# A change to a kernel

A Trainium2 kernel in raw Bass. Each change is traced through the code before it is run; then its result is given, and at the end why.

## The inputs

From the reference program:

~~~python
D_MODEL = 1024
BATCH = 1
SEQ = 256
DEPTH = 2
EPS = 1e-6
CONV_WIDTH = 4
LRU_WIDTH = D_MODEL // 2
LRU_BLOCKS = 8
LRU_BLOCK = LRU_WIDTH // LRU_BLOCKS
LRU_C = 8.0
ATT_HEAD_DIM = 64
ATT_Q_HEADS = (D_MODEL // 2) // ATT_HEAD_DIM
ATT_KV_HEADS = 2
ATT_GROUPS = ATT_Q_HEADS // ATT_KV_HEADS
ATT_Q_WIDTH = ATT_Q_HEADS * ATT_HEAD_DIM
ATT_KV_WIDTH = ATT_KV_HEADS * ATT_HEAD_DIM
WINDOW = 128
ROPE_THETA = 10000.0
EVEN_IN_COLS = 2 * LRU_WIDTH + ATT_Q_WIDTH + 2 * ATT_KV_WIDTH
EVEN_MIX_WIDTH = LRU_WIDTH + ATT_Q_WIDTH
D_FF_DENSE = 2816
GDN_HEADS = 8
GDN_HEAD_DIM = 128
GDN_WIDTH = GDN_HEADS * GDN_HEAD_DIM
GDN_CHUNK = 64
ODD_IN_COLS = 4 * GDN_WIDTH + 2 * GDN_HEADS
N_EXPERTS = 8
TOP_K = 2
D_FF_EXPERT = 3584
N_EVEN = (DEPTH + 1) // 2
N_ODD = DEPTH // 2
HEAD_DIM = 64
N_HEADS = D_MODEL // HEAD_DIM
HEADS_A = (N_HEADS * 3) // 8
HEADS_B = N_HEADS // 4
HEADS_C = N_HEADS - HEADS_A - HEADS_B
D_A = HEADS_A * HEAD_DIM
D_B = HEADS_B * HEAD_DIM
CONV_A_WIDTH = 31
def setup_inputs(seed=0):
    out = dict(first_inputs(seed))
    for name, value in second_inputs(seed + 1).items():
        if name != "x":
            out[name + "_2"] = value
    return out
def setup_inputs(seed=0):
    import zlib
    import numpy as np
    out = dict(_drawn_inputs(seed))
    spreads = {}
    factors = {'e_k_norm': 7.249}
    for name, (base, spread) in spreads.items():
        noise = np.random.default_rng([zlib.crc32(name.encode()), seed]).standard_normal(out[name].shape)
        drawn = base * np.exp(spread * noise) if base else spread * noise
        out[name] = jnp.asarray(drawn.astype(out[name].dtype))
    for name, factor in factors.items():
        out[name] = (out[name] * factor).astype(out[name].dtype)
    return out
~~~

## The kernel

This version passes the check below. Parts that the changes do not touch are left out, as marked.

~~~python
from contextlib import ExitStack
import numpy as np
import concourse.bass as bass
from concourse import mybir
F32 = mybir.dt.float32
F32R = mybir.dt.float32r
I32 = mybir.dt.int32
ALU = mybir.AluOpType
ACT = mybir.ActivationFunctionType
AX = mybir.AxisListType
P = 128
SEQ, D = 256, 1024
NT = SEQ // P
KT = D // P
HALF = 512
# ... lines 16 to 20 left out
HQ, HKV, DH = 8, 2, 64
# ... lines 22 to 25 left out
FU = 256
NU = DFF // FU
PIECE = KT * FU
GH = 8
NLEV = 7
NE, FE = 8, 3584
FC = 512
NC = FE // FC
# ... lines 34 to 75 left out
def place(nc, ctx, w):
    m = Place()
    def sb(name, width, dt=F32):
        return ctx.enter_context(nc.sbuf_tensor(name, [P, width], dt))
    def cut(t, at, *dims):
        n = 1
        for d in dims:
            n *= d
        ap = t[:, at:at + n]
        if len(dims) == 2:
            return ap.rearrange("p (a b) -> p a b", b=dims[1])
        if len(dims) == 3:
            return ap.rearrange("p (a b c) -> p a b c", b=dims[1], c=dims[2])
        return ap
    m.w = w
    m.sig = Signals(nc, ctx)
    m.ps = [ctx.enter_context(nc.psum_tensor(f"bank{i}", [P, HALF], F32)) for i in range(8)]
# ... lines 93 to 108 left out
    m.q_int = sb("q_int", 2, I32)
    with nc.sbuf_tensor("mslot3", [P, KT * HALF], F32) as mslot3, nc.sbuf_tensor("xn", [P, NT * D], F32) as xn, \
            nc.sbuf_tensor("xT", [P, KT * SEQ], F32) as xT:
        m.mslot.append(mslot3)
# ... lines 113 to 120 stand in the diff
    f0 = R - 3 * PIECE
    m.splits = {u: i for i, u in enumerate((1, 4, 6, 7, 9))}
    rows = m.xn.rearrange("p t d -> p (t d)")
    m.diag, m.scales = rows[:, 0:SEQ], rows[:, SEQ:2 * SEQ]
    m.fslot = [m.scr(f0 + i * PIECE, PIECE) for i in range(3)]
    m.whi = [sb(f"weights_hi{i}", PIECE, F32R) for i in range(3)]
    m.wlo = [sb(f"weights_lo{i}", PIECE, F32R) for i in range(3)]
# ... lines 128 to 133 stand in the diff
    pe.matmul(out, stationary[0], moving[1], start=False, stop=False)
    return pe.matmul(out, stationary[1], moving[0], start=False, stop=stop)
def mix_blocks(w):
    def cols(t, a, b):
# ... lines 138 to 159 left out
def block_used(eng, m, i):
    eng.wait_ge(m.sig[f"m_used{i % 4}"], i // 4 + 1)
def block_in(pe, m, i):
    pe.wait_ge(m.sig[f"m_in{i % 4}"], 16 * (i // 4 + 1))
def ffn_piece(kind, u):
    if isinstance(u, int) and u == 0 and kind != "down":
        return {"gate": 0, "up": 1}[kind]
    if isinstance(u, int) and u == NU - 1 and kind == "down":
        return 3 * NU - 1
    return 3 * u + {"gate": -1, "down": 3, "up": 1}[kind]
KINDS = {"gate": 0, "up": 1, "down": 2}
SWAPPED = 3
ROW_SCALE = 6
def ffn_load(sp, m, v, w_gate, w_up, w_down, ahead):
    s = m.sig
    g = w_gate.rearrange("(k p) f -> p k f", p=P)
    up = w_up.rearrange("(k p) f -> p k f", p=P)
    dn = w_down.rearrange("(k p) n -> p k n", p=P)
    inner = lambda i: m.fslot[i].rearrange("p (k f) -> p k f", k=KT)
    def free(kind, u):
        if isinstance(u, int) and u == 0:
            if v > 0:
                sp.wait_ge(s["f_lo"], 3 * NU * (v - 1) + ffn_piece(kind, NU - 1) + 1)
        elif isinstance(u, int):
            sp.wait_ge(s["f_lo"], 3 * NU * v + ffn_piece(kind, u - 1) + 1)
        elif kind == "down":
            sp.wait_ge(s["f_lo"], 3 * NU * v + 3 * u + 1)
        else:
            sp.wait_ge(s["f_lo"], 3 * NU * v + 3 * u - {"gate": 3, "up": 1}[kind])
    def gate(u):
        free("gate", u)
        sp.dma_start(inner(0), g[:, :, bass.ds(u * FU, FU)]).then_inc(s["f_gin"], 16)
    def up_(u):
        free("up", u)
        sp.dma_start(inner(1), up[:, :, bass.ds(u * FU, FU)]).then_inc(s["f_uin"], 16)
    def down(u):
        free("down", u)
        sp.dma_start(m.fslot[2].rearrange("p (k n) -> p k n", n=D),
                     dn[:, bass.ds(u * (FU // P), FU // P), :]).then_inc(s["f_din"], 16)
    gate(0)
    up_(0)
    gate(1)
    down(0)
    up_(1)
    for u, block in enumerate(ahead, 1):
        gate(u + 1)
        down(u)
        load_block(sp, m, block)
        up_(u + 1)
    with sp.Fori(1 + len(ahead), NU - 1) as u:
        gate(u + 1)
        down(u)
        up_(u + 1)
    down(NU - 1)
def add_residual(dve, m, t, half, psum, scale=None):
    r = m.res[:, t, half * HALF:(half + 1) * HALF]
    if scale is None:
        last = dve.tensor_tensor(r, psum[:, :], r, ALU.add)
    else:
        last = dve.scalar_tensor_tensor(r, psum[:, :], scale, r, ALU.mult, ALU.add)
# ... lines 220 to 229 left out
    bank = k // 2 + {0: 0, AFTER_EXPERTS: 3}.get(u, 2)
# ... lines 231 to 240 left out
def norm_scale(dve, m, u, t):
# ... lines 242 to 244 left out
    cols = slice(0, D) if t == 0 else slice(0, HALF)
    dve.tensor_scalar(m.xn[:, t, cols], m.res[:, t, cols], m.rstd[t], None, ALU.mult).then_inc(m.sig["n_xn_d"], 1)
def ffn_entry_dve(dve, m, u, gain, v, scale):
    s = m.sig
    for k in range(KT):
        dve.wait_ge(s["n_xh"], KT // 2 * m.splits[u] + k // 2 + 1)
        dve.scalar_tensor_tensor(m.xl[:, k, :], turned(m, u, k),
                                 gain[:, k:k + 1], m.xh[:, k, :], ALU.mult, ALU.subtract).then_inc(s["n_xl"], 1)
# ... lines 253 to 258 left out
        last = dve.tensor_scalar(m.diag[:, t * P:(t + 1) * P], m.c["ident"], m.rstd[t], None, ALU.mult)
# ... lines 260 to 289 left out
    act.activation(m.part1, m.ss1a, ACT.Copy, scale=1.0 / D, bias=EPS)
# ... lines 291 to 307 left out
    act.activation(m.part1, m.ss1a, ACT.Copy, scale=1.0 / D, bias=EPS)
    for k in range(KT):
        act.wait_ge(s["n_tr"], rows_turned(m, u) + k // 2 + 1)
        last = act.activation(m.xh[:, k, :], turned(m, u, k), ACT.Copy, scale=gain[:, k:k + 1])
# ... lines 312 to 319 left out
def norm_act(act, m, u, gain):
# ... lines 321 to 323 left out
    act.activation(m.xn[:, 1, HALF:D], m.res[:, 1, HALF:D], ACT.Copy, scale=m.rstd[1]).then_inc(s["n_xn_a"], 1)
# ... lines 325 to 331 left out
def norm_pe(pe, m, u, t):
# ... lines 333 to 336 left out
    rows = m.res if raw else m.xn
# ... lines 338 to 347 left out
        last = pe.transpose(turned(m, u, k)[:, t * P:(t + 1) * P], rows[:, t, k * P:(k + 1) * P], m.c["ident"])
        if t == 1 and k % 2 == 1:
            last.then_inc(s["n_tr"], 1)
def xT_in(pe, m, u, k):
    n = scaled(m, u)
    side = "n_xT_d" if k // 2 % 2 == 0 else "n_xT_a"
    pe.wait_ge(m.sig[side], 4 * n + k // 4 * 2 + k % 2 + 1)
# ... lines 355 to 357 left out
        for half in range(2):
# ... lines 359 to 372 left out
    for half in range(2):
# ... lines 374 to 379 left out
    for half in range(2):
        block_used(dve, m, i + half)
        add_residual(dve, m, 1, half, m.ps[banks[2 + half]])
def ffn_pe(pe, m, v, u_in, u_out):
    s, at = m.sig, v * NU
    def parts(i, n):
        return [t[i][:, :].rearrange("p (k n) -> p k n", n=n) for t in (m.whi, m.wlo)]
    def split_in(kind, u, side="f_lo"):
        pe.wait_ge(s[side], 3 * at + ffn_piece(kind, u) + 1)
    def inner(kind, u, bank, done, arriving=False):
        hi, lo = parts(ffn_place(v, kind, u), FU)
        tiles = range(FU // P)
        cols = lambda j: slice(j * P, (j + 1) * P)
        def wide(j, k):
            both = m.x2[:, k].rearrange("p i t -> p (i t)")
            pe.matmul(m.ps[bank + j][:, :], hi[:, k, cols(j)], both, start=(k == 0), stop=False)
        def narrow(j):
            for k in range(KT):
                last = pe.matmul(m.ps[bank + j][:, 0:SEQ], lo[:, k, cols(j)], m.xh[:, k, :],
                                 start=False, stop=(k == KT - 1))
            last.then_inc(s[done], 1)
        if arriving:
            for k in range(KT):
                pe.wait_ge(s["n_xl"], KT * m.splits[u_in] + k + 1)
                for j in tiles:
                    wide(j, k)
            split_in(kind, u)
            for j in tiles:
                narrow(j)
            return
        for j in tiles:
            for k in range(KT):
                wide(j, k)
            if j == 0:
                split_in(kind, u)
            narrow(j)
# ... lines 416 to 425 left out
    def down_part(u, t, half, first, final):
        hi, lo = parts(ffn_place(v, "down", NU - 1 if final else None), D)
        hh, hl = ffn_hidden(m, last=final)
        cols, tok = slice(half * HALF, (half + 1) * HALF), slice(t * P, (t + 1) * P)
# ... lines 430 to 434 left out
    def down(u, first=False):
        split_in("down", u)
        pe.wait_ge(s["f_h"], u + at + 1)
        for t in range(NT):
            for half in range(2):
                last = down_part(u, t, half, first, False)
        last.then_inc(s["f_ddone"], 1)
# ... lines 442 to 446 left out
    down(0, first=True)
# ... lines 448 to 456 left out
    for t, half in ((0, 0), (0, 1), (1, 0)):
# ... lines 458 to 460 left out
    for half in range(2):
        down_part(NU - 1, 0, half, False, True).then_inc(s["f_out"], 1)
    for half in range(2):
        if half == 1:
            down_part(NU - 2, 1, half, False, False)
        last = down_part(NU - 1, 1, half, False, True)
# ... lines 467 to 472 left out
def ffn_hidden(m, last):
    if last:
        x2 = m.x2.rearrange("p k i t -> p (k i t)")
# ... lines 476 to 480 left out
    gate = 1 if v == SWAPPED else 0
# ... lines 482 to 505 left out
    dve.tensor_tensor(m.wlo[to][:, :], m.fslot[i], m.whi[to][:, :], ALU.subtract).then_inc(m.sig["f_lo"], 1)
# ... lines 507 to 509 left out
    halves = [slice(j * SEQ, (j + 1) * SEQ) for j in range(FU // P)]
# ... lines 511 to 513 left out
        for j, cols in enumerate(halves):
# ... lines 515 to 546 left out
    f.silu, f.h, f.glow, f.ulow = (flat[:, i * HALF:(i + 1) * HALF] for i in range(4))
# ... lines 548 to 552 left out
    halves = [slice(j * SEQ, (j + 1) * SEQ) for j in range(FU // P)]
    def gate(u):
        for j, cols in enumerate(halves):
# ... lines 556 to 563 left out
    def hidden(u, last=False):
        hh, hl = (flat(t) for t in ffn_hidden(m, last))
        for j, cols in enumerate(halves):
            dve.wait_ge(s["f_ucopy"], 2 * (u + at) + j + 1)
            dve.tensor_tensor(f.ulow[:, cols], m.ps[2 + j][:, 0:SEQ], f.ulow[:, cols], ALU.add)
        dve.drain().then_inc(s["f_usum"], 2)
        dve.wait_ge(s["f_silu"], u + at + 1)
        dve.tensor_tensor(f.h, f.ulow, f.silu, ALU.mult)
        dve.drain()
        if not last and not (v == 0 and isinstance(u, int) and u == 0):
            dve.wait_ge(s["f_ddone"], u + at)
        dve.tensor_copy(hh, f.h)
        dve.drain()
        dve.tensor_tensor(hl, f.h, hh, ALU.subtract).then_inc(s["f_h"], 1)
# ... lines 578 to 593 left out
    for half in range(2):
# ... lines 595 to 639 left out
    e.aa, e.th, e.hh = (m.scr(i * 1024, LT, SEQ) for i in range(4, 7))
# ... lines 641 to 662 left out
    for part in (range(KT // 2), range(KT // 2, KT)):
# ... lines 664 to 697 left out
        rows = slice((h % 2) * DH, (h % 2 + 1) * DH)
# ... lines 699 to 703 left out
        last = score(0, h, 4 + h % 2, (h // 2) * P)
    last.then_inc(s["e_sc"], 1)
    for h in range(HQ):
        last = score(1, h, (6, 2)[h // 4] + h % 2, (h // 2 % 2) * 2 * P)
# ... lines 708 to 713 left out
    for bank, name in ((0, "w_a"), (2, "w_i")):
# ... lines 715 to 720 left out
        last = pe.transpose(m.ps[6 + h // 4][:, (h % 4) * P:(h % 4 + 1) * P], e.p0[:, h, :], c["ident"])
# ... lines 722 to 746 left out
    def out(t, half, ks, start=False, stop=False):
# ... lines 748 to 753 left out
    for half in range(2):
        block_in(pe, m, B_EVEN + 4 + half)
        out(0, half, range(LT, KT), start=True)
    pe.wait_ge(s["e_dve"], E_DVE["od", 1])
    for half in range(2):
        out(1, half, range(LT, KT), start=True)
    pe.wait_ge(s["e_dve"], E_DVE["ylru", 1])
    for half in range(2):
        out(0, half, range(LT), stop=True).then_inc(s["o_done"], 1)
# ... lines 763 to 769 left out
    act.activation(e.lexp, e.lmag, ACT.Exp, scale=-1.0).then_inc(s["e_act"], 1)
# ... lines 771 to 785 left out
    for bank, out, bias, wait in ((0, e.rg, "b_a", 1), (2, e.gi, "b_i", 2)):
# ... lines 787 to 797 left out
    for i, bank in ((3, 0), (5, 2)):
# ... lines 799 to 855 left out
        last = dve.tensor_copy(e.kd[:, t].rearrange("p h (a d) -> p h a d", a=2), bc(k, 2, 2))
# ... lines 857 to 898 left out
        last = dve.scalar_tensor_tensor(p0[:, b], m.ps[4 + b][:, :].rearrange("p (a k) -> p a k", a=4), DH ** -0.5,
                                        bc(c["window"][:, P:2 * P], 1, 4), ALU.mult, ALU.add)
    last.then_inc(s["e_dve"], 1)
    lowest(0)
    for half in range(2):
# ... lines 904 to 945 left out
    o.S, o.tmp = pair(14336)
# ... lines 947 to 955 left out
    o.v.update(ssq=o.v["x"], sdq=o.v["neg"], f=o.v["mag"], rb=o.v["ex"], br=o.v["z"], kdf=o.v["z2"], f2=o.v["sp"])
# ... lines 957 to 960 left out
def heads4(bank):
    return bank[:, :].rearrange("p (h e) -> p h e", h=4)
# ... lines 963 to 965 left out
    bank = 0 if name in RING[0] else 1
    return bank, RING[bank].index(name)
def ring_free(pe, m, name):
    bank, n = ring(name)
# ... lines 970 to 973 left out
    bank, n = ring(name)
# ... lines 975 to 991 left out
    def project(name, parts=(0, 1)):
# ... lines 993 to 1005 left out
    def gate(n, parts=(0, 1)):
        t, half = n // 2, n % 2
        i = B_ODD + 6 + half
        for part in parts:
# ... lines 1010 to 1017 left out
    def turn(name, src, t, heads):
        bank = ring_free(pe, m, name)
        for h in heads:
            last = pe.transpose(bank[:, (h % 4) * P:(h % 4 + 1) * P], src[:, h, tok(t)], c["ident"])
        last.then_inc(filled(m, name), 1)
    for k in range(1, NLEV):
        last = pe.transpose(at(6 + (k - 1) // 4, k - 1), c["level"][:, k * P:(k + 1) * P], c["ident"])
# ... lines 1025 to 1143 left out
        last = pe.matmul(at(2 + h // 4, h), o.KD[:, h, :], o.U[0][:, h, :], start=True, stop=True)
# ... lines 1145 to 1149 left out
        last = pe.matmul(at(2 + h // 4, h), o.kT[:, h, tok(1)], o.S[:, h, :], start=True, stop=True)
# ... lines 1151 to 1153 left out
        last = pe.matmul(at(4 + h // 4, h), o.AT[0][:, h, :], o.U[0][:, h, :], start=True, stop=True)
# ... lines 1155 to 1174 left out
        last = pe.matmul(at(6 + h // 4, h), o.AT[1][:, h, :], o.U[1][:, h, :], start=False, stop=True)
# ... lines 1176 to 1178 left out
    for half in range(2):
# ... lines 1180 to 1189 left out
def odd_act(act, m):
# ... lines 1191 to 1201 left out
    def silu(name):
        n = PROJECTED.index(name)
        act.wait_ge(s["d_conv"], n + 1)
        x = {"K": o.kT, "V": o.vT, "Q": o.qT}[name[0]][:, 2 * (n % 4):2 * (n % 4) + 2, :]
        act.activation(x, x, ACT.Silu).then_inc(s["d_silu"], 1)
        if name[0] != "V":
            act.drain()
            act.activation(o.sq[:, 2 * (n % 4):2 * (n % 4) + 2, :], x, ACT.Square).then_inc(s["d_sq"], 1)
# ... lines 1210 to 1222 left out
        last = act.activation(o.qdT[:, 4 * g:4 * g + 4, :], heads4(m.ps[4 + g]), ACT.Exp)
# ... lines 1224 to 1239 left out
    def turned(i):
        a = i % 4
        act.wait_ge(s["d_Tp"], i + 1)
        act.activation(o.T[a // 2][:, a % 2 * 4:a % 2 * 4 + 4, :], heads4(m.ps[3]), ACT.Copy).then_inc(s["d_T"], 1)
    def gate(n):
        ring_full(act, m, f"G{n}")
        t, half = n // 2, n % 2
# ... lines 1247 to 1263 left out
        last = act.activation(o.S[:, 4 * g:4 * g + 4, :], heads4(m.ps[2 + g]), ACT.Copy)
# ... lines 1265 to 1279 left out
    def turned_out(t, bank):
        act.wait_ge(s["d_otr"], t + 1)
        act.activation(o.yT[:, 0:4, t * P:(t + 1) * P], heads4(m.ps[bank]), ACT.Copy).then_inc(s["d_ota"], 1)
# ... lines 1283 to 1289 left out
def odd_dve(dve, m):
# ... lines 1291 to 1296 left out
    def taps(name):
        n = PROJECTED.index(name)
        x = {"K": o.kT, "V": o.vT, "Q": o.qT}[name[0]]
        first = {"K": GH, "V": 2 * GH, "Q": 0}[name[0]] + 2 * (n % 4)
# ... lines 1301 to 1303 left out
    def conv(name, parts=(0, 1)):
# ... lines 1305 to 1322 left out
    dve.tensor_tensor(levels, levels, bc(c["ident"], 1, NLEV - 1), ALU.add)
# ... lines 1324 to 1351 left out
        dve.scalar_tensor_tensor(o.LT[t], o.dec[t], 1.0, bc(c["before"], 1, GH), ALU.min, ALU.mult)
# ... lines 1353 to 1373 left out
        dve.tensor_tensor(o.LT[t][:, four(g), :], o.LT[t][:, four(g), :], bc(c["ident"], 1, 4),
                          ALU.add).then_inc(s["d_L"], 1)
# ... lines 1376 to 1384 left out
        bank = ring_full(dve, m, f"TRK{g}")
# ... lines 1386 to 1389 left out
        bank = ring_full(dve, m, f"TRV{a}")
# ... lines 1391 to 1424 left out
        for half in range(2):
# ... lines 1426 to 1444 left out
    def turned_out(t, bank):
        dve.wait_ge(s["d_otr"], t + 1)
        dve.tensor_copy(o.yT[:, 4:8, t * P:(t + 1) * P], heads4(m.ps[bank + 1])).then_inc(s["d_otd"], 1)
    solution(0)
    bank = ring_full(dve, m, "SSQ")
# ... lines 1450 to 1465 left out
        last = dve.tensor_tensor(o.BV[1][:, four(g), :], o.BV[1][:, four(g), :], o.tmp[:, four(g), :], ALU.subtract)
# ... lines 1467 to 1488 left out
TURNED_LOGITS = 23600 - 3 * PIECE + D
def moe_mem(m):
# ... lines 1491 to 1504 stand in the diff
    at = [0]
    def tiny(n):
# ... lines 1507 to 1509 left out
    r.lg, r.sel1, r.sel2, r.sel, r.ahead, r.rk1 = (te(tiny(NT * NE)) for _ in range(6))
    r.m1, r.m2, r.ex, r.w1, r.w2 = (tiny(NT) for _ in range(5))
    pairs = lambda ap: ap.rearrange("p (t e f) -> p t e f", t=NT, e=NE)
# ... lines 1513 to 1515 left out
    r.most, r.over = tiny(1), tiny(1)
    r.rank = te(tiny(NT * STEPS))
    r.gates = te(tiny(NT * STEPS))
    return r
def moe_load(sp, m):
# ... lines 1521 to 1531 left out
    def piece(q, e, kind, c, begin=False):
# ... lines 1533 to 1538 left out
        for half in range(2):
# ... lines 1540 to 1553 left out
    def first(q, e, begin=False):
        piece(q, e, "gate", 0, begin)
        piece(q, e, "up", 0, begin)
        if begin:
            sp.wait_ge(s["d_ota"], 2)
            sp.wait_ge(s["d_otd"], 2)
# ... lines 1560 to 1574 stand in the diff
    router = m.s["router"].rearrange("p (k e) -> p k e", k=KT)
    for k in range(KT):
        xT_in(pe, m, 3, k)
        last = pe.matmul(m.ps[0][0:NE, 0:SEQ], router[:, k, :], m.xT[:, k, :], start=(k == 0), stop=(k == KT - 1))
    last.then_inc(s["r_lg"], 1)
    pe.wait_ge(s["r_lgTc"], 1)
    for t in range(NT):
# ... lines 1582 to 1602 stand in the diff
        for half in parts:
# ... lines 1604 to 1614 stand in the diff
        pe.wait_ge(s["r_h"], i + 2)
# ... lines 1616 to 1676 stand in the diff
            cols = slice(side * HALF, (side + 1) * HALF)
            for half, (hi, lo) in halves(q, "down", NC - 1, FC // P // 2):
                for j in range(FC // P // 2):
                    k = half * FC // P // 2 + j
                    last = split_product(pe, m.ps[3 + side][:, :], (r.hh_last[:, k, :], r.hl_last[:, k, :]),
                                         (hi[:, j, cols], lo[:, j, cols]), start=False, stop=k == FC // P - 1)
            last.then_inc(s["r_side"], 1)
    def last_back(q):
        for half in range(2):
# ... lines 1686 to 1712 stand in the diff
        number, place, slot, filled = moe_piece(kind, c)
        for half in halves:
# ... lines 1715 to 1726 stand in the diff
        act.activation(r.silu, m.ps[0][:, :], ACT.Silu).then_inc(s["r_silu"], 1)
# ... lines 1728 to 1739 stand in the diff
        hi(q, "down", c - 1, halves=(1,))
    def y_hi(q, last=False):
        if not last:
            act.wait_ge(s["r_used"], moe_used(q, "down", NC - 1))
        for side in range(2):
            if last:
# ... lines 1746 to 1780 stand in the diff
    ffn_hi(act, m, 1, "up", 0)
def moe_dve(dve, m):
    s, r, c = m.sig, moe_mem(m), m.c
    def lo(q, kind, ch, halves=(0, 1)):
        number, place, slot, _ = moe_piece(kind, ch)
        for half in halves:
            dve.wait_ge(s["r_hi"], q * PIECES + number + half + 1)
# ... lines 1788 to 1796 stand in the diff
        dve.wait_ge(s["r_silu"], q * NC + ch + 1)
        dve.tensor_tensor(r.h, r.silu, m.ps[1][:, :], ALU.mult).then_inc(s["r_h"], 1)
    def hidden_lo(i, hi=r.hh, out=r.hl):
        dve.wait_ge(s["r_hh"], i + 1)
        dve.tensor_tensor(out, heads4(m.ps[2]), hi, ALU.subtract).then_inc(s["r_hl"], 1)
    def chunk(q, ch, last=False):
        hidden(q, ch - 1)
        lo(q, "up", ch)
        lo(q, "down", ch - 1, halves=(0,))
        hidden_lo(q * NC + ch - 1)
        lo(q, "down", ch - 1, halves=(1,))
        if not last:
            lo(q, "gate", ch + 1)
    def y_lo(q):
        for side in range(2):
            cols = slice(side * HALF, (side + 1) * HALF)
            dve.wait_ge(s["r_yh"], 2 * q + side + 1)
            dve.tensor_tensor(r.yl[:, cols], m.ps[3 + side][:, :], r.yh[:, cols], ALU.subtract).then_inc(s["r_yl"], 1)
    def add(q, t, half, last=False):
        dve.wait_ge(s["r_scat"], 4 * q + (2 * half + t if last else 2 * t + half) + 1)
# ... lines 1817 to 1839 stand in the diff
    dve.tensor_tensor(r.earlier, bc(c["iota"][:, 0:NE], 1, NE), bc(c["iota"][:, 0:NE], 2, NE), ALU.is_lt)
    dve.wait_ge(s["r_lg"], 1)
    dve.tensor_copy(r.lgT[0:NE, :], m.ps[0][0:NE, 0:SEQ]).then_inc(s["r_lgTc"], 1)
# ... lines 1843 to 1852 left out
    dve.drain()
# ... lines 1854 to 1860 stand in the diff
    one, two = (r.above[:, :, i, :] for i in range(2))
    dve.tensor_tensor(one, r.sel1, r.lg, ALU.mult)
    dve.tensor_tensor(two, r.sel2, r.lg, ALU.mult)
    dve.drain()
# ... lines 1865 to 1871 stand in the diff
    dve.tensor_reduce(r.most, m.ps[1][:, 16:24], AX.X, ALU.max)
    dve.drain()
    for n in range(2):
        dve.tensor_scalar(r.rank[:, :, n * NE:(n + 1) * NE], r.rk1, -1.0 - n * P, None, ALU.add)
# ... lines 1876 to 1888 stand in the diff
    dve.reciprocal(r.w1, r.w2)
    dve.drain()
    dve.tensor_tensor(r.w2, r.ex, r.w1, ALU.mult)
# ... lines 1892 to 1895 left out
    for n in range(2):
        dve.tensor_tensor(r.gates[:, :, n * NE:(n + 1) * NE], r.sel1, r.sel2, ALU.add)
# ... lines 1898 to 1915 stand in the diff
    add(final, 1, 0, last=True)
    add(final, 0, 1, last=True).then_inc(s["n_res"], 2)
    add(final, 1, 1, last=True).then_inc(s["n_res"], 1)
# ... lines 1919 to 2012 left out
def second_act(act, m, l):
    s, c, base, p = m.sig, second_mem(m), B_SECOND + 8 * l, m.s2[l]
    block_used(act, m, base + 1)
    for i in range(2):
        src, dst = two_banks(m, 2, c.sg, i)
# ... lines 2018 to 2026 left out
    for i in range(2):
        src, part = two_banks(m, 6, c.ccs, i)
# ... lines 2029 to 2031 left out
    act.activation(c.mixT[:, AT:AT + 2, :], m.ps[5][:, :].rearrange("p (j t) -> p j t", j=2),
                   ACT.Copy).then_inc(s["c_ybT"], 1)
# ... lines 2034 to 2043 left out
def second_dve(dve, m, l):
# ... lines 2045 to 2050 left out
    for i in range(2):
        src, sg = two_banks(m, 0, c.sg, i)
# ... lines 2053 to 2055 left out
    for i in range(TAPS_A):
# ... lines 2057 to 2064 left out
        if i == 20:
# ... lines 2066 to 2072 left out
            for i in range(2):
                src, cc = two_banks(m, 0, c.ccs, i)
# ... lines 2075 to 2078 left out
        if i == 24:
            block_used(dve, m, base + 5)
            for i in range(2):
                src, z = two_banks(m, 2, c.zacc, i)
# ... lines 2083 to 2097 left out
    for t in range(NT):
        dve.tensor_scalar(c.xh[:, t, :], m.ps[2 + t][:, 0:DA], c.mv[2 + t][:, 0:1], c.r[:, 2 + t:3 + t],
                          ALU.subtract, ALU.mult).then_inc(s["c_xh"], 1)
# ... lines 2101 to 2151 left out
def build(nc, w, out):
    with ExitStack() as ctx:
# ... lines 2154 to 2159 left out
        def _(sp):
# ... lines 2161 to 2165 left out
            for part in (slice(0, KT // 2), slice(KT // 2, KT)):
                sp.dma_start(mblock(m, B_EVEN)[:, part, :], m.blocks[B_EVEN][0][:, part, :]).then_inc(
# ... lines 2168 to 2174 left out
                load_block(sp, m, i)
            ffn_load(sp, m, 0, w["e_ffn_w_gate"][0], w["e_ffn_w_up"][0], w["e_ffn_w_down"][0],
                     range(B_ODD, B_ODD + 4))
            for i in range(B_ODD + 4, B_SECOND):
                load_block(sp, m, i)
            moe_load(sp, m)
            for l in range(LAYERS2):
                first = B_SECOND + 8 * l
                ffn_load(sp, m, 1 + 2 * l, w["ffn1_w_gate_2"][l], w["ffn1_w_up_2"][l], w["ffn1_w_down_2"][l],
                         range(first, first + 4))
                for i in range(first + 4, first + 8):
                    load_block(sp, m, i)
                ffn_load(sp, m, 2 + 2 * l, w["ffn2_w_gate_2"][l], w["ffn2_w_up_2"][l], w["ffn2_w_down_2"][l],
                         ())
            sp.wait_ge(s["f_h"], 5 * NU)
            sp.dma_start(final_gain(m), w["final"]).then_inc(s["gains_in"], 16)
            to = out[0].rearrange("(t p) d -> p t d", p=P)
            for i, (t, at, end) in enumerate(((0, 0, D), (1, 0, HALF), (1, HALF, D))):
                sp.wait_ge(s["out_ready"], i + 1)
                sp.dma_start(to[:, t, at:end], m.xn[:, t, at:end]).then_inc(s["out_st"], 16)
# ... lines 2195 to 2249 left out
def constants():
# ... lines 2251 to 2255 left out
    turn = lambda a: a.astype(f).reshape(NT, P, half).transpose(1, 0, 2).reshape(P, NT * half)
# ... lines 2257 to 2260 left out
    parts = {
# ... lines 2262 to 2276 left out
def rows(a, times=1):
# ... lines 2278 to 2285 left out
def kernel(**inputs):
# ... lines 2287 to 2289 left out
    parts = {
# ... lines 2291 to 2306 left out
    for l in range(LAYERS2):
        parts = {
# ... lines 2309 to 2328 left out
~~~

## The check

Each version is built for the chip and then run in the instruction-level simulator with its race detector on. The run must end, and the outputs must be finite and agree with the reference within bounds. A version can fail by a data race, a semaphore race, a deadlock, NaN or inf, wrong values, a read of memory that it has not written, or a refusal by the build. The simulator fills memory that was never written with NaN and refuses most reads of bytes that still belong to an earlier tile.

## Change 1, to the kernel above

~~~diff
--- before.py
+++ after.py
@@ -113,8 +113,8 @@
         m.xn, m.xT = cut(xn, 0, NT, D), cut(xT, 0, KT, SEQ)
     sb("mslot3_rest", KT * HALF - NT * D)
     m.xnh, m.xnl = cut(sb("xn_hi", NT * D, F32R), 0, NT, D), cut(sb("xn_lo", NT * D, F32R), 0, NT, D)
-    sb("xT_rest", KT * SEQ - 2 * SEQ)
-    m.oh, m.ohT = sb("one_hot", SEQ, F32R)[:, :], sb("one_hot_T", SEQ, F32R)[:, :]
+    sb("xT_rest", KT * SEQ - 4 * SEQ)
+    m.oh, m.ohT = sb("one_hot", 2 * SEQ, F32R)[:, :], sb("one_hot_T", 2 * SEQ, F32R)[:, :]
     R = 23600
     with nc.sbuf_tensor("scratch", [P, R], F32) as scratch:
         m.scr = lambda at, *dims: cut(scratch, at, *dims)
@@ -128,6 +128,8 @@
     m.x2 = cut(sb("x_parts", KT * 2 * SEQ, F32R), 0, KT, 2, SEQ)
     m.xh, m.xl = m.x2[:, :, 0, :], m.x2[:, :, 1, :]
     m.hh, m.hl = sb("hidden_hi", HALF, F32R), sb("hidden_lo", HALF, F32R)
+    sb("scratch_rest", f0 + PIECE - 6 * PIECE - KT * 2 * SEQ - 2 * HALF)
+    m.xg = cut(sb("x_pair", 2 * PIECE, F32R), 0, 2, KT, 2 * P)
     return m
 def split_product(pe, out, stationary, moving, start, stop):
     pe.matmul(out, stationary[0], moving[0], start=start, stop=False)
@@ -1491,14 +1493,14 @@
     r = Place()
     flat = lambda t: t.rearrange("p k t -> p (k t)")
     x2 = m.x2.rearrange("p k i t -> p (k i t)")
-    r.xgh, r.xgl, r.yh, r.yl = (x2[:, i * KT * P:(i + 1) * KT * P] for i in range(4))
-    r.xgh, r.xgl = (t.rearrange("p (k t) -> p k t", k=KT) for t in (r.xgh, r.xgl))
+    r.yh, r.yl = (x2[:, (2 + i) * KT * P:(3 + i) * KT * P] for i in range(2))
+    r.xg = [m.xg[:, i] for i in range(2)]
     xT = flat(m.xT)
     r.silu, r.h = xT[:, 0:FC], xT[:, FC:2 * FC]
     r.oh = m.oh.rearrange("p (t s) -> p t s", t=NT)
-    r.oh32, r.ohT = r.oh.bitcast(F32), m.ohT
+    r.oh32, r.ohT = r.oh.bitcast(F32), m.ohT.rearrange("p (e t) -> p e t", e=2)
     r.hh, r.hl = (t[:, :].rearrange("p (j t) -> p j t", j=FC // P) for t in (m.hh, m.hl))
-    r.hh_last, r.hl_last = r.xgh[:, 0:FC // P, :], r.xgl[:, 0:FC // P, :]
+    r.hh_last, r.hl_last = (x2[:, i * FC:(i + 1) * FC].rearrange("p (j t) -> p j t", j=FC // P) for i in range(2))
     r.slot = [m.mslot[i // 2][:, i % 2 * PIECE:(i % 2 + 1) * PIECE] for i in range(SLOTS)]
     r.gain = m.fslot[0][:, 0:D]
     r.xnh, r.xnl = m.xnh, m.xnl
@@ -1560,15 +1562,17 @@
             sp.dma_start(r.gain, w["ln_ffn"][1:2, :].to_broadcast([P, D])).then_inc(s["gains_in"], 16)
         piece(q, e, "gate", 1, begin)
     first(0, 0, begin=True)
-    final = moe_last(sp, m)
+    pairs = moe_pairs(sp, m)
+    final = sp.snap(pairs * 2 + 1, min_val=NE - 1, max_val=2 * NE - 1)
     with sp.Fori(0, final) as q:
         e, after = sp.snap(q & (NE - 1), min_val=0, max_val=NE - 1), sp.snap((q + 1) & (NE - 1), min_val=0, max_val=NE - 1)
         rest(q, e)
         first(q + 1, after)
     rest(final, NE - 1)
-def moe_last(eng, m):
+def moe_pairs(eng, m):
     eng.wait_ge(m.sig["r_q"], 1)
-    return eng.value_load(m.q_int[0:1, 0:1], min_val=NE - 1, max_val=2 * NE - 1)
+    return eng.value_load(m.q_int[0:1, 0:1], min_val=NE // 2 - 1, max_val=NE - 1)
+HI_BANKS, LO_BANKS = (5, 6, 7, 1), (2, 5, 6, 7)
 def moe_pe(pe, m):
     s, r, c = m.sig, moe_mem(m), m.c
     pe.drain().then_inc(s["r_used"], PE_AHEAD)
@@ -1582,21 +1586,26 @@
         last = pe.transpose(m.ps[1][:, 32 + t * NE:32 + (t + 1) * NE], r.lgT[0:NE, t * P:(t + 1) * P],
                             c["ident"][0:NE, 0:NE])
     last.then_inc(s["r_lg"], 1)
-    pe.wait_ge(s["r_sel"], 1)
+    pe.wait_ge(s["r_choice"], 1)
     pe.matmul(m.ps[1][:, 0:NE], c["before"], r.sel[:, 0, :], start=True, stop=True)
     pe.matmul(m.ps[1][:, NE:2 * NE], c["ones"], r.sel[:, 0, :], start=True, stop=False)
     pe.matmul(m.ps[1][:, NE:2 * NE], c["before"], r.sel[:, 1, :], start=False, stop=True)
     pe.matmul(m.ps[1][:, 16:24], c["ones"], r.sel[:, 0, :], start=True, stop=False)
     pe.matmul(m.ps[1][:, 16:24], c["ones"], r.sel[:, 1, :], start=False, stop=True).then_inc(s["r_rank"], 1)
-    def gather(n):
-        pe.wait_ge(s["r_oh"], n + 1)
-        for src, banks, there in ((r.xnh, (5, 6), "r_xnh"), (r.xnl, (7, 1), "r_xnl")):
-            if isinstance(n, int):
-                pe.wait_ge(s[there], 1)
-            for k in range(KT):
+    def gather(p, part):
+        first = isinstance(p, int)
+        if part == 0:
+            pe.wait_ge(s["r_oh"], p + 1)
+        if first:
+            pe.wait_ge(s[("r_xnh", "r_xnl")[part]], 1)
+        for i, bank in enumerate((HI_BANKS, LO_BANKS)[part]):
+            if part == 1 and i:
+                pe.wait_ge(s["r_xg"], i if first else p * 8 + i - 2)
+            for k in (2 * i, 2 * i + 1):
                 for t in range(NT):
-                    last = pe.matmul(m.ps[banks[k // 4]][:, (k % 4) * P:(k % 4 + 1) * P],
-                                     src[:, t, k * P:(k + 1) * P], r.oh[:, t, :], start=(t == 0), stop=(t == NT - 1))
+                    last = pe.matmul(m.ps[bank][:, (k % 2) * 2 * P:(k % 2 + 1) * 2 * P],
+                                     (r.xnh, r.xnl)[part][:, t, k * P:(k + 1) * P], r.oh[:, t, :],
+                                     start=(t == 0), stop=(t == NT - 1))
             last.then_inc(s["r_gath"], 1)
     def halves(q, kind, ch, k, parts=(0, 1)):
         number, place, _, _ = moe_piece(kind, ch)
@@ -1604,11 +1613,12 @@
             pe.wait_ge(s["r_lo"], q * PIECES + number + half + 1)
             i = (place + half) % PLACES
             yield half, [t[i][:, :].rearrange("p (k n) -> p k n", k=k) for t in (m.whi, m.wlo)]
-    def inner(q, bank, kind, ch):
+    def inner(q, side, bank, kind, ch):
+        mine = slice(side * P, (side + 1) * P)
         for half, (hi, lo) in halves(q, kind, ch, KT // 2):
             for j in range(KT // 2):
                 k = half * KT // 2 + j
-                last = split_product(pe, m.ps[bank][:, :], (r.xgh[:, k, :], r.xgl[:, k, :]),
+                last = split_product(pe, m.ps[bank][:, :], (r.xg[0][:, k, mine], r.xg[1][:, k, mine]),
                                      (hi[:, j, :], lo[:, j, :]), start=(k == 0), stop=(k == KT - 1))
             last.then_inc(s["r_used"], 1)
     def turn(i):
@@ -1616,61 +1626,78 @@
         for j in range(FC // P):
             last = pe.transpose(m.ps[2][:, j * P:(j + 1) * P], r.h[:, j * P:(j + 1) * P], c["ident"])
         last.then_inc(s["r_hT"], 1)
-    def down(q, ch, first=False, final=False, parts=(0, 1)):
+    def down(q, ch, first=False, final=False, parts=(0, 1), held=False):
         pe.wait_ge(s["r_hl"], q * NC + ch + 1)
+        hh, hl = (r.hh_last, r.hl_last) if held else (r.hh, r.hl)
         for half, (hi, lo) in halves(q, "down", ch, FC // P // 2, parts):
             for j in range(FC // P // 2):
                 k = half * FC // P // 2 + j
                 for side in range(2):
                     cols = slice(side * HALF, (side + 1) * HALF)
-                    last = split_product(pe, m.ps[3 + side][:, :], (r.hh[:, k, :], r.hl[:, k, :]),
+                    last = split_product(pe, m.ps[3 + side][:, :], (hh[:, k, :], hl[:, k, :]),
                                          (hi[:, j, cols], lo[:, j, cols]),
                                          start=first and k == 0, stop=final and k == FC // P - 1)
             last.then_inc(s["r_used"], 1)
-    def chunk(q, ch, first=False):
+    def chunk(q, side, ch, first=False):
         pe.wait_ge(s["r_silu"], q * NC + ch)
-        inner(q, 0, "gate", ch)
+        inner(q, side, 0, "gate", ch)
         if first:
             pe.wait_ge(s["r_add"], q + 1)
         turn(q * NC + ch - 1)
-        inner(q, 1, "up", ch)
+        inner(q, side, 1, "up", ch)
         down(q, ch - 1, first=first)
-    def begin(q):
-        pe.wait_ge(s["r_xg"], 2 * q + 2)
-        inner(q, 0, "gate", 0)
-    def bring_back(q, t):
+    def between(q, p, side):
+        if side == 1:
+            pe.wait_ge(s["r_xg"], p * 8 + 14)
+        inner(q + 1, 1 - side, 0, "gate", 0)
+        bring_back(q, p, side, 0)
+        inner(q + 1, 1 - side, 1, "up", 0)
+        bring_back(q, p, side, 1)
+    def bring_back(q, p, side, t):
         if t == 0:
-            pe.wait_ge(s["r_ohT"], q + 1)
+            pe.wait_ge(s["r_ohT"], p + 1)
             pe.wait_ge(s["r_yl"], 2 * q + 2)
         for half in range(2):
             bank, cols = m.ps[((5, 6), (7, 2))[t][half]], slice(half * HALF, (half + 1) * HALF)
-            pe.matmul(bank[:, :], r.ohT[:, t * P:(t + 1) * P], r.yh[:, cols], start=True, stop=False)
-            pe.matmul(bank[:, :], r.ohT[:, t * P:(t + 1) * P], r.yl[:, cols], start=False,
-                      stop=True).then_inc(s["r_scat"], 1)
-    def middle(q, gather_next):
-        chunk(q, 1, first=True)
-        for t in range(NT):
-            last = pe.transpose(m.ps[7][:, t * P:(t + 1) * P], r.oh32[:, t, :], c["ident"])
-        last.then_inc(s["r_ohTp"], 1)
-        if gather_next:
-            with pe.Fori(2, NC) as ch:
-                chunk(q, ch)
-            pe.wait_ge(s["r_silu"], q * NC + NC)
-            turn(q * NC + NC - 1)
-            pe.wait_ge(s["r_ohT"], q + 1)
-            gather(q + 1)
-            down(q, NC - 1, final=True)
-            return
-        with pe.Fori(2, NC - 1) as ch:
-            chunk(q, ch)
+            rows = r.ohT[:, side, t * P:(t + 1) * P]
+            pe.matmul(bank[:, :], rows, r.yh[:, cols], start=True, stop=False)
+            pe.matmul(bank[:, :], rows, r.yl[:, cols], start=False, stop=True).then_inc(s["r_scat"], 1)
+    def ending(q, side):
         pe.wait_ge(s["r_silu"], q * NC + NC - 1)
-        inner(q, 0, "gate", NC - 1)
+        inner(q, side, 0, "gate", NC - 1)
         turn(q * NC + NC - 2)
-        inner(q, 1, "up", NC - 1)
+        inner(q, side, 1, "up", NC - 1)
         down(q, NC - 2, parts=(0,))
         pe.wait_ge(s["r_silu"], q * NC + NC)
         turn(q * NC + NC - 1)
         down(q, NC - 2, parts=(1,))
+    def even(q, p):
+        chunk(q, 0, 1, first=True)
+        for e in range(2):
+            for t in range(NT):
+                last = pe.transpose(m.ps[7][:, (e * NT + t) * P:(e * NT + t + 1) * P], r.oh32[:, t, e * P:(e + 1) * P],
+                                    c["ident"])
+        last.then_inc(s["r_ohTp"], 1)
+        with pe.Fori(2, NC - 1) as ch:
+            chunk(q, 0, ch)
+        ending(q, 0)
+        down(q, NC - 1, final=True, held=True)
+    def odd(q, p):
+        chunk(q, 1, 1, first=True)
+        with pe.Fori(2, NC) as ch:
+            chunk(q, 1, ch)
+        pe.wait_ge(s["r_silu"], q * NC + NC)
+        turn(q * NC + NC - 1)
+        pe.wait_ge(s["r_ohT"], p + 1)
+        gather(p + 1, 0)
+        down(q, NC - 1, parts=(0,))
+        gather(p + 1, 1)
+        down(q, NC - 1, final=True, parts=(1,))
+    def odd_last(q):
+        chunk(q, 1, 1, first=True)
+        with pe.Fori(2, NC - 1) as ch:
+            chunk(q, 1, ch)
+        ending(q, 1)
     def last_down(q):
         pe.wait_ge(s["r_hl"], q * NC + NC)
         for side in range(2):
@@ -1686,27 +1713,32 @@
             pe.wait_ge(s["r_yl"], 2 * q + half + 1)
             cols = slice(half * HALF, (half + 1) * HALF)
             for t in range(NT):
-                bank = m.ps[((5, 6), (7, 2))[t][half]]
-                pe.matmul(bank[:, :], r.ohT[:, t * P:(t + 1) * P], r.yh[:, cols], start=True, stop=False)
-                pe.matmul(bank[:, :], r.ohT[:, t * P:(t + 1) * P], r.yl[:, cols], start=False,
-                          stop=True).then_inc(s["r_scat"], 1)
-    gather(0)
-    begin(0)
-    inner(0, 1, "up", 0)
-    final = moe_last(pe, m)
-    with pe.Fori(0, final) as q:
-        middle(q, True)
-        begin(q + 1)
-        bring_back(q, 0)
-        inner(q + 1, 1, "up", 0)
-        bring_back(q, 1)
-    middle(final, False)
-    pe.wait_ge(s["r_ohT"], final + 1)
-    last_down(final)
-    last_back(final)
+                bank, rows = m.ps[((5, 6), (7, 2))[t][half]], r.ohT[:, 1, t * P:(t + 1) * P]
+                pe.matmul(bank[:, :], rows, r.yh[:, cols], start=True, stop=False)
+                pe.matmul(bank[:, :], rows, r.yl[:, cols], start=False, stop=True).then_inc(s["r_scat"], 1)
+    for part in range(2):
+        gather(0, part)
+    pe.wait_ge(s["r_xg"], 6)
+    pe.wait_ge(s["r_xg0"], 2)
+    inner(0, 0, 0, "gate", 0)
+    inner(0, 0, 1, "up", 0)
+    pairs = moe_pairs(pe, m)
+    with pe.Fori(0, pairs) as p:
+        even(p * 2, p)
+        between(p * 2, p, 0)
+        odd(p * 2 + 1, p)
+        between(p * 2 + 1, p, 1)
+    even(pairs * 2, pairs)
+    between(pairs * 2, pairs, 0)
+    odd_last(pairs * 2 + 1)
+    pe.wait_ge(s["r_ohT"], pairs + 1)
+    last_down(pairs * 2 + 1)
+    last_back(pairs * 2 + 1)
     pe.drain().then_inc(s["r_end"], 1)
     norm_pe(pe, m, AFTER_EXPERTS, 0)
     norm_pe(pe, m, AFTER_EXPERTS, 1)
+def pair_of(bank):
+    return bank[:, :].rearrange("p (k s) -> p k s", k=2)
 def moe_act(act, m):
     s, r = m.sig, moe_mem(m)
     def hi(q, kind, c, halves=(0, 1)):
@@ -1715,12 +1747,11 @@
             act.wait_ge(s[f"r_in{slot + half}"], (q * NC + filled + 1) * 16)
             act.wait_ge(s["r_used"], q * PIECES + number + half + 1)
             act.activation(m.whi[(place + half) % PLACES][:, :], r.slot[slot + half], ACT.Copy).then_inc(s["r_hi"], 1)
-    def gathered(n):
-        for i, (out, banks) in enumerate(((r.xgh, (5, 6)), (r.xgl, (7, 1)))):
-            act.wait_ge(s["r_gath"], 2 * n + i + 1)
-            for g in range(2):
-                last = act.activation(out[:, 4 * g:4 * g + 4, :], heads4(m.ps[banks[g]]), ACT.Copy)
-            last.then_inc(s["r_xg"], 1)
+    def gathered(p, part, which=range(4)):
+        for i in which:
+            act.wait_ge(s["r_gath"], p * 8 + 4 * part + i + 1)
+            act.activation(r.xg[part][:, 2 * i:2 * i + 2, :], pair_of(m.ps[(HI_BANKS, LO_BANKS)[part][i]]),
+                           ACT.Copy).then_inc(s["r_xg"], 1)
     def silu(q, c):
         act.wait_ge(s["r_used"], moe_used(q, "gate", c))
         act.wait_ge(s["r_h"], q * NC + c + 1)
@@ -1728,12 +1759,12 @@
     def hidden_hi(i, out=r.hh):
         act.wait_ge(s["r_hT"], i + 1)
         act.activation(out, heads4(m.ps[2]), ACT.Copy).then_inc(s["r_hh"], 1)
-    def chunk(q, c, copy_rows=False):
+    def chunk(q, c, p=None):
         hi(q, "gate", c)
         hi(q, "up", c)
-        if copy_rows:
-            act.wait_ge(s["r_ohTp"], q + 1)
-            act.activation(r.ohT, m.ps[7][:, 0:SEQ], ACT.Copy).then_inc(s["r_ohT"], 1)
+        if p is not None:
+            act.wait_ge(s["r_ohTp"], p + 1)
+            act.activation(r.ohT, pair_of(m.ps[7]), ACT.Copy).then_inc(s["r_ohT"], 1)
         hi(q, "down", c - 1, halves=(0,))
         hidden_hi(q * NC + c - 1)
         silu(q, c)
@@ -1746,35 +1777,51 @@
                 act.wait_ge(s["r_side"], side + 1)
             act.activation(r.yh[:, side * HALF:(side + 1) * HALF], m.ps[3 + side][:, :],
                            ACT.Copy).then_inc(s["r_yh"], 1)
-    def middle(q):
+    def even(q, p):
         chunk(q, 1)
-        chunk(q, 2, copy_rows=True)
+        chunk(q, 2, p)
         with act.Fori(3, NC) as c:
             chunk(q, c)
-    hi(0, "gate", 0)
-    act.wait_ge(s["r_xn"], 1)
-    act.activation(r.xnh, m.xn, ACT.Copy).then_inc(s["r_xnh"], 1)
-    act.wait_ge(s["r_e"], 1)
-    act.activation(r.ex, r.ex, ACT.Exp).then_inc(s["r_ed"], 1)
-    hi(0, "up", 0, halves=(0,))
-    gathered(0)
-    hi(0, "up", 0, halves=(1,))
-    silu(0, 0)
-    final = moe_last(act, m)
-    with act.Fori(0, final) as q:
-        middle(q)
+        last_hidden(q)
+        hi(q + 1, "gate", 0)
+        y_hi(q)
+        hi(q + 1, "up", 0)
+        silu(q + 1, 0)
+    def last_hidden(q):
+        hi(q, "down", NC - 1, halves=(0,))
+        hidden_hi(q * NC + NC - 1, r.hh_last)
+        hi(q, "down", NC - 1, halves=(1,))
+    def odd(q, p):
+        with act.Fori(1, NC) as c:
+            chunk(q, c)
         hi(q, "down", NC - 1)
         hidden_hi(q * NC + NC - 1)
         hi(q + 1, "gate", 0, halves=(0,))
-        gathered(q + 1)
+        gathered(p + 1, 0)
+        gathered(p + 1, 1)
         hi(q + 1, "gate", 0, halves=(1,))
         y_hi(q)
         hi(q + 1, "up", 0)
         silu(q + 1, 0)
-    middle(final)
-    hi(final, "down", NC - 1, halves=(0,))
-    hidden_hi(final * NC + NC - 1, r.hh_last)
-    hi(final, "down", NC - 1, halves=(1,))
+    hi(0, "gate", 0)
+    act.wait_ge(s["r_xn"], 1)
+    act.activation(r.xnh, m.xn, ACT.Copy).then_inc(s["r_xnh"], 1)
+    act.wait_ge(s["r_choice"], 2)
+    act.activation(r.ex, r.ex, ACT.Exp).then_inc(s["r_ed"], 1)
+    hi(0, "up", 0, halves=(0,))
+    gathered(0, 0)
+    gathered(0, 1, (0, 1))
+    hi(0, "up", 0, halves=(1,))
+    silu(0, 0)
+    pairs = moe_pairs(act, m)
+    with act.Fori(0, pairs) as p:
+        even(p * 2, p)
+        odd(p * 2 + 1, p)
+    even(pairs * 2, pairs)
+    final = pairs * 2 + 1
+    with act.Fori(1, NC) as c:
+        chunk(final, c)
+    last_hidden(final)
     act.wait_ge(s["r_used"], moe_used(final, "down", NC - 2))
     ffn_hi(act, m, 1, "gate", 0)
     y_hi(final, last=True)
@@ -1788,9 +1835,11 @@
             i = (place + half) % PLACES
             dve.tensor_tensor(m.wlo[i][:, :], r.slot[slot + half], m.whi[i][:, :],
                               ALU.subtract).then_inc(s["r_lo"], 1)
-    def one_hot(n):
+    def one_hot(p):
         for t in range(NT):
-            dve.tensor_scalar(r.oh[:, t, :], c["iota"], r.rank[:, t, bass.ds(n, 1)], None, ALU.is_equal)
+            for e in range(2):
+                dve.tensor_scalar(r.oh[:, t, e * P:(e + 1) * P], c["iota"], r.rank[:, t, bass.ds(p * 2 + e, 1)], None,
+                                  ALU.is_equal)
         dve.drain().then_inc(s["r_oh"], 1)
     def hidden(q, ch):
         dve.wait_ge(s["r_used"], moe_used(q, "up", ch))
@@ -1817,23 +1866,36 @@
         x = m.res[:, t, half * HALF:(half + 1) * HALF]
         return dve.scalar_tensor_tensor(x, m.ps[((5, 6), (7, 2))[t][half]][:, :], r.gates[:, t, bass.ds(q, 1)], x,
                                         ALU.mult, ALU.add)
-    def middle(q, more):
+    def last_hidden(q):
+        lo(q, "down", NC - 1, halves=(0,))
+        hidden_lo(q * NC + NC - 1, r.hh_last, r.hl_last)
+        lo(q, "down", NC - 1, halves=(1,))
+    def even(q, p, more):
         chunk(q, 1)
         chunk(q, 2)
         if more:
-            dve.wait_ge(s["r_ohTp"], q + 1)
-            one_hot(q + 1)
+            dve.wait_ge(s["r_ohTp"], p + 1)
+            one_hot(p + 1)
         with dve.Fori(3, NC - 1) as ch:
             chunk(q, ch)
         chunk(q, NC - 1, last=True)
         hidden(q, NC - 1)
-        if more:
-            lo(q, "down", NC - 1)
-            hidden_lo(q * NC + NC - 1)
-        else:
-            lo(q, "down", NC - 1, halves=(0,))
-            hidden_lo(q * NC + NC - 1, r.hh_last, r.hl_last)
-            lo(q, "down", NC - 1, halves=(1,))
+        last_hidden(q)
+        following(q)
+    def odd(q):
+        with dve.Fori(1, NC - 1) as ch:
+            chunk(q, ch)
+        chunk(q, NC - 1, last=True)
+        hidden(q, NC - 1)
+    def following(q):
+        lo(q + 1, "gate", 0)
+        y_lo(q)
+        lo(q + 1, "up", 0)
+        add(q, 0, 0)
+        add(q, 0, 1)
+        lo(q + 1, "gate", 1)
+        add(q, 1, 1)
+        add(q, 1, 0).then_inc(s["r_add"], 1)
     dve.wait_ge(s["gains_in"], 32)
     dve.wait_ge(s["n_tr"], rows_turned(m, 3) + 4)
     dve.tensor_tensor(m.xn, m.xn, bc(r.gain, 1, NT), ALU.mult).then_inc(s["r_xn"], 1)
@@ -1854,7 +1916,7 @@
     dve.tensor_reduce(r.ahead, r.above, AX.X, ALU.add)
     dve.drain()
     dve.tensor_scalar(r.sel, r.ahead, 2.0, None, ALU.is_lt)
-    dve.drain().then_inc(s["r_sel"], 1)
+    dve.drain().then_inc(s["r_choice"], 1)
     dve.tensor_scalar(r.sel1, r.ahead, 0.0, None, ALU.is_equal)
     dve.tensor_scalar(r.sel2, r.ahead, 1.0, None, ALU.is_equal)
     dve.drain()
@@ -1865,7 +1927,7 @@
     dve.tensor_reduce(r.m1, one, AX.X, ALU.add)
     dve.tensor_reduce(r.m2, two, AX.X, ALU.add)
     dve.drain()
-    dve.tensor_tensor(r.ex, r.m2, r.m1, ALU.subtract).then_inc(s["r_e"], 1)
+    dve.tensor_tensor(r.ex, r.m2, r.m1, ALU.subtract).then_inc(s["r_choice"], 1)
     dve.wait_ge(s["r_rank"], 1)
     dve.scalar_tensor_tensor(r.rk1, m.ps[1][:, 0:NT * NE].rearrange("p (t e) -> p t e", t=NT), 1.0, r.sel,
                              ALU.add, ALU.mult)
@@ -1876,13 +1938,16 @@
     dve.tensor_scalar(r.over, r.most, float(P), None, ALU.is_gt)
     dve.drain()
     one_hot(0)
-    dve.tensor_scalar(m.q_int[:, 0:1], r.over, float(NE), float(NE - 1), ALU.mult, ALU.add)
+    dve.tensor_scalar(m.q_int[:, 0:1], r.over, float(NE // 2), float(NE // 2 - 1), ALU.mult, ALU.add)
     dve.drain().then_inc(s["r_q"], 1)
     dve.drain().then_inc(s["r_h"], 1)
     dve.drain().then_inc(s["r_add"], 1)
     dve.wait_ge(s["r_xnh"], 1)
     dve.tensor_tensor(r.xnl, m.xn, r.xnh, ALU.subtract).then_inc(s["r_xnl"], 1)
     lo(0, "gate", 0)
+    for i in (2, 3):
+        dve.wait_ge(s["r_gath"], 4 + i + 1)
+        dve.tensor_copy(r.xg[1][:, 2 * i:2 * i + 2, :], pair_of(m.ps[LO_BANKS[i]])).then_inc(s["r_xg0"], 1)
     dve.wait_ge(s["r_ed"], 1)
     dve.tensor_scalar(r.w2, r.ex, 1.0, None, ALU.add)
     dve.drain()
@@ -1898,18 +1963,17 @@
     dve.drain()
     lo(0, "up", 0)
     lo(0, "gate", 1)
-    final = moe_last(dve, m)
-    with dve.Fori(0, final) as q:
-        middle(q, True)
-        lo(q + 1, "gate", 0)
-        y_lo(q)
-        lo(q + 1, "up", 0)
-        add(q, 0, 0)
-        add(q, 0, 1)
-        lo(q + 1, "gate", 1)
-        add(q, 1, 1)
-        add(q, 1, 0).then_inc(s["r_add"], 1)
-    middle(final, False)
+    pairs = moe_pairs(dve, m)
+    with dve.Fori(0, pairs) as p:
+        even(p * 2, p, True)
+        odd(p * 2 + 1)
+        lo(p * 2 + 1, "down", NC - 1)
+        hidden_lo((p * 2 + 1) * NC + NC - 1)
+        following(p * 2 + 1)
+    even(pairs * 2, pairs, False)
+    final = pairs * 2 + 1
+    odd(final)
+    last_hidden(final)
     ffn_lo(dve, m, 1, "gate", 0)
     y_lo(final)
     add(final, 0, 0, last=True)
~~~

### Trace

1. The diff, in order.
   - `place`: `one_hot` and `one_hot_T` widen to 512; new `scratch_rest` and `x_pair` (`m.xg`).
   - `moe_mem`: gathered rows move from `x2` to `m.xg`; `hh_last`/`hl_last` sit at `x2` 0..1024.
   - SP: `moe_pairs` yields 3 or 7; `final = pairs * 2 + 1`.
   - PE: `r_sel` becomes `r_choice`; gathers are per pair in banks 5,6,7,1 and 2,5,6,7; `between`, `even`, `odd`, `odd_last`.
   - ACT: `gathered` in eighths, `r_ohT` per pair, new loops.
   - DVE: pair `one_hot`, `r_xg0` copies, `following`, new loops.

2. Trip counts. `r.over` is 0 or 1, so q_int is 0*4+3=3 or 4+3=7. Final is 7 or 15, as SP's snap bounds 7..15 say. `one_hot(p + 1)` reads rank columns up to 2*7+1=15. The rank is built for `n*NE` with n in 0,1, which covers 16 columns. Consistent.

3. Do the `r_xg` counts agree? Initially ACT adds 4+2=6, and DVE adds 2 to `r_xg0`; PE waits 6 and 2. Each loop adds 8, so after trip p the count is 8p+14, exactly `p * 8 + 14`. In `gather(p+1, 1)` the wait is (p+1)*8+i-2 = 8p+6+i: the first i high copies, and low bank i (5,6,7) is high bank i-1. Low bank 2 has no wait of its own; `down(q, NC - 1, parts=(0,))` ahead of it waits `r_hl` q*NC+NC, so `hidden_lo` has read bank 2. For gather 0, bank 2 held turned rows, and `xT_in` for every k precedes it on PE. Closed.

4. Banks 5, 6, 7 and 1 in a later `gather(p+1, 0)`. `chunk(q, 1, 1, first=True)` waits `r_add` q+1, so the previous adds have read 5, 6, 7 and 2. Bank 7's one-hot transposes are covered by the `r_ohT` wait at p+1. Bank 1 was read by `hidden`, and `turn(q*NC+NC-1)` waits `r_h` q*NC+NC+1, including the initial increment. Nothing is open.

5. Shapes: one bank holds two k of 256 columns, and `pair_of` gives [128,2,256], matching `r.xg[part][:, 2i:2i+2, :]`. Transposes at (e*2+t)*128 match `r.ohT` with 256 per e. Each start clears the bank's bits, which the Trainium skill's PSUM page says leaves data alone; the preceding group of that bank is already complete. Sound.

6. Could the ACT, PE and DVE order lock in `odd`? ACT's gate 0 half 1 of the next expert is number 43 from the expert's base. With three places it needs 41 uses, that is, down 6 half 0. PE does that half between the two gathers, and it needs `r_hl`. ACT has done both down halves and `hidden_hi` already, and DVE does `lo`, `hidden_lo` next. `gather(p+1, 1)` i=1..3 need only ACT's high copies, which precede the low ones. No cycle on the printed lines. `moe_piece` is left out; its behaviour for a register c=1 is not judged.

7. `hh_last` in `even`: `ending` turns chunk 6 before down 5 half 1 has read `hh`, so chunk 6 goes to `x2` 0..1024; `yh`, `yl` occupy 2048..4096. No overlap. `r_choice` has two increments, both on DVE, with drains between them, so thresholds 1 and 2 are distinct.

8. Where does `x_pair` lie? The new filler equals f0 + 2048 - 12288 - 4096 - 1024. With f0 = 23600 - 6144 = 17456 it is 2096. The tensors after the closed `scratch` block fill its bytes again: `whi`/`wlo` 0..12288, `x2` to 16384, `hh`/`hl` to 17408, filler to 19504, `x_pair` 19504..23600. The last figure is R exactly.
   But `m.fslot = [m.scr(f0 + i * PIECE, PIECE) ...]` gives slot 0 at 17456..19504, slot 1 at 19504..21552, and slot 2 at 21552..23600. So `r.xg[0]` is `fslot[1]` and `r.xg[1]` is `fslot[2]`. Previously the gathered rows were in `x2`, outside these slots.

9. Who writes `fslot[1]` next, and behind what wait? The `build` lines put `ffn_load(sp, m, 1 + 2 * l, ...)` straight after `moe_load(sp, m)`, and the latter ends with `rest(final, NE - 1)`, no wait following. In `ffn_load`, `gate(0)` and then `up_(0)` are issued. For u = 0 and v = 1, `free` waits `f_lo` >= 3*NU*0 + ffn_piece("up", NU-1) + 1. That counts splits of feed-forward 0, all finished before the experts. It passes at once. No line of `ffn_load` is left out.

10. Can SP be there while PE still reads `xg[0]`? SP's last expert load is down 6, numbers 40 and 41. Each slot fills NC=7 times for 42 half pieces, so there are six slots, and those two replace numbers 34 and 35, gate 6. The body of `piece` is left out, but a free slot needs only that gate 6 has been split, or at most used. PE's `odd_last` then still has `inner(q, side, 1, "up", NC - 1)`, numbers 36 and 37, reading `r.xg[0][:, k, mine]` for all eight k. Issue of the load is not held by `r_used` 38 on any printed line.

11. Does some other wait order it? `gate(1)` after `up_(0)` waits for `f_lo` of the new feed-forward, incremented by `ffn_lo(dve, m, 1, "gate", 0)` after `last_hidden(final)`. That holds `down(0)` into `fslot[2]` until PE has turned chunk 6, past its `xg[1]` reads. It stands behind `up_(0)`, so it does not protect `fslot[1]`. The Trainium skill's DMA page states that a wait takes place on the issuing sequencer before dispatch, so with that wait already met nothing holds this DMA.

12. Weighing. Counts, banks and queue order close. The unordered pair is SP's DMA of `up` columns 0..256 into 19504..21552 against PE's last reads of `xg[0]` there. It arises once, at the end of the experts, whichever pair count is loaded. Wrong values may follow from it, but the detector should meet the unordered accesses first. The forecast is a data race.

Verdict before the run: it fails with a data race (chance of passing: 6 in 100).

### Result

The version failed with a data race.

~~~text
RaceCondition: Single-core race (core 0)
WRITE(scratch) without proper synchronization with prior op READ(x_pair) which is PE instruction #6358, but this WRITE is only synchronized with PE instructions through #6344. The current op is SDMA packets on HWDGE queue of SP (qSPDynamicHW) engines 0,1,2,3,4,5,6,7,8,9,10,11,12,13,14,15 (#395 on engine 0).
Prior Instruction I-4145 :  PE Matmult out=[dt.float32@bank0_set:[[512, 128], [1, 512]]] in=[dt.float32r@weights_lo1_set:[[2048, 128], [1, 512]], dt.float32r@x_pair_set+128:[[4096, 128], [1, 128]]] start_tensor_calc=False stop_tensor_calc=False tile_size=(128, 128) tile_position=(0, 0) 
Current Instruction I-471 :  SP DMACopy wait:S[f_lo]>=32 out=[dt.float32@scratch_set+19504:[[23600, 128], [256, 8], [1, 256]]] in=[dt.float32@in_ffn1_w_up_2_set:[[2816, 128], [360448, 8], [1, 256]]] queue=qSPDynamicHW mode=Copy oob_is_err=True cce_op=AluOpType.bypass single_packet=False ant_dge_precooked=True  update:S[f_uin]+=16
~~~

## Trying a fix

Steps 8 to 11 found it: the write at scratch+19504 is `up_(0)` into `fslot[1]`, the read of x_pair is PE's last "up" product from `xg[0]`, and `f_lo` 32 was met long before. SP needs a wait for PE; `r_hT` at the last turn covers both halves of `x_pair`.

~~~diff
--- before.py
+++ after.py
@@ -1570,4 +1570,5 @@
         first(q + 1, after)
     rest(final, NE - 1)
+    sp.wait_ge(m.sig["r_hT"], final * NC + NC)
 def moe_pairs(eng, m):
     eng.wait_ge(m.sig["r_q"], 1)
~~~

Each expert turns `NC` chunks, so `r_hT` reaches `final * NC + NC` only at the last turn, behind every read of `x_pair` in PE order. All expert loads are issued before the wait, and ACT and DVE need the new `gate(0)` only after `last_hidden(final)`, which itself needs that turn, so no cycle appears. PE alone raises this semaphore. What remains is a later fault, such as wrong values, that the race hid. Chance of passing: 87 in 100.

The patched version passed the check.

The run confirms that the `r_hT` wait orders `up_(0)` behind PE's reads; the patched version was not run on a chip. It cures the fault but also holds `gate(0)` until the last expert's last turn, although its `fslot[0]` ends where `x_pair` begins; by the printed lines a wait between `gate(0)` and `up_(0)` would be enough. "PE's last "up" product" is false: the message's bank 0 belongs to a "gate" product.

## Why change 1 failed

The code supplies the rule: when the bytes of a load slot get another reader on a compute engine, the next load into them must be ordered after that reader, here by its own wait or by an earlier one that implies it. Before the change the gathered rows lay in `x2`, outside the slots, so `up_(0)` needed no wait beyond `f_lo` and SP's earlier ones. Matmuls complete in program order, by the Trainium skill's TensorE page, so the last turn marks the reads as finished. Without the new wait nothing on a chip holds this DMA either, so PE may read overwritten rows there (not run).

The trace in hindsight. Steps 8 to 10 decided it and hold: the address sum, the met wait, and the PE reads still to come. The sums recompute: 17456 − 15360 = 2096, `x_pair` ends at 23600, and gate 6 is numbers 34 and 35.

Step 10 rested on the left-out body of `piece`, hedged as gate 6 "split, or at most used". The message shows a gate read unordered, likely gate 6, which favours "split"; the trace named only the later up product. Step 6 left `moe_piece` unjudged; the patched version keeps those loops and runs to the end.

To carry over. When a buffer is moved onto bytes that a later phase's loader also fills, work out both address ranges and check that some wait or explicit drain at or before the loader's first write to each overlapped slot orders that write after the new readers, not just after the slot's old users.
